# A change to a kernel

A Trainium2 kernel in Tile. Each change is traced through the code before it is run; then its result is given, and at the end why.

## The inputs

From the reference program:

~~~python
D_MODEL = 1024
BATCH = 1
SEQ = 512
DEPTH = 2
MLA_HEADS = 8
MLA_NOPE = 64
MLA_ROPE = 32
MLA_V = 64
Q_LORA = 384
KV_LORA = 256
ROPE_BASE = 10000.0
DSA_HEADS = 8
DSA_DIM = 64
IDX_HEADS = 8
IDX_DIM = 32
TOPK_MAX = 256
D_MIX = MLA_HEADS * MLA_V + DSA_HEADS * DSA_DIM
N_EXPERTS = 16
N_GROUPS = 4
EXPERTS_PER_GROUP = N_EXPERTS // N_GROUPS
TOP_K_EXPERTS = 2
GROUP_SCORE_K = 2
D_FF_EXPERT = 512
ALPHA = (2.0 * DEPTH) ** 0.25
BETA = (8.0 * DEPTH) ** -0.25
Q_BLOCK = 128
LN_EPS = 1e-5
RMS_EPS = 1e-6
SPLIT_SIZES = (Q_LORA, KV_LORA, MLA_ROPE, DSA_HEADS * DSA_DIM, DSA_DIM, DSA_DIM,
               IDX_HEADS * IDX_DIM, IDX_DIM, IDX_HEADS)
SPLIT_POINTS = tuple(int(v) for v in np.cumsum(SPLIT_SIZES)[:-1])
IN_COLS = int(sum(SPLIT_SIZES))
DSA_V_START = int(sum(SPLIT_SIZES[:5]))
kernel_name = 'hybrid_mla_dsa_grouped_moe_deepnorm'
_drawn_inputs = setup_inputs
def setup_inputs(seed: int = 0) -> dict:
    key = jax.random.key(seed)
    ks = jax.random.split(key, 20)
    f32 = jnp.float32
    nrm = lambda k, shape, s: jax.random.normal(k, shape, f32) * s
    col_scale = np.ones((IN_COLS,), np.float32)
    col_scale[DSA_V_START:DSA_V_START + DSA_DIM] = BETA
    w_in = nrm(ks[1], (DEPTH, D_MODEL, IN_COLS), D_MODEL ** -0.5) * jnp.asarray(col_scale)
    return {
        'x': jax.random.normal(ks[0], (BATCH, SEQ, D_MODEL), f32),
        'w_in': w_in,
        'q_norm_g': 1.0 + nrm(ks[2], (DEPTH, Q_LORA), 0.02),
        'w_q_up': nrm(ks[3], (DEPTH, Q_LORA, MLA_HEADS * (MLA_NOPE + MLA_ROPE)), Q_LORA ** -0.5),
        'kv_norm_g': 1.0 + nrm(ks[4], (DEPTH, KV_LORA), 0.02),
        'w_uk': nrm(ks[5], (DEPTH, KV_LORA, MLA_HEADS * MLA_NOPE), KV_LORA ** -0.5),
        'w_uv': nrm(ks[6], (DEPTH, KV_LORA, MLA_HEADS * MLA_V), BETA * KV_LORA ** -0.5),
        'w_o': nrm(ks[7], (DEPTH, D_MIX, D_MODEL), BETA * D_MIX ** -0.5),
        'ln1_g': 1.0 + nrm(ks[8], (DEPTH, D_MODEL), 0.02),
        'ln1_b': nrm(ks[9], (DEPTH, D_MODEL), 0.02),
        'router_w': nrm(ks[10], (D_MODEL, N_EXPERTS), D_MODEL ** -0.5),
        'router_bias': nrm(ks[11], (N_EXPERTS,), 0.01),
        'w_gate': nrm(ks[12], (DEPTH, N_EXPERTS, D_MODEL, D_FF_EXPERT), BETA * D_MODEL ** -0.5),
        'w_up': nrm(ks[13], (DEPTH, N_EXPERTS, D_MODEL, D_FF_EXPERT), BETA * D_MODEL ** -0.5),
        'w_down': nrm(ks[14], (DEPTH, N_EXPERTS, D_FF_EXPERT, D_MODEL), BETA * D_FF_EXPERT ** -0.5),
        'ln2_g': 1.0 + nrm(ks[15], (DEPTH, D_MODEL), 0.02),
        'ln2_b': nrm(ks[16], (DEPTH, D_MODEL), 0.02),
    }
def setup_inputs(seed=0):
    import zlib
    import numpy as np
    out = dict(_drawn_inputs(seed))
    spreads = {}
    factors = {'q_norm_g': 8.0, 'kv_norm_g': 8.0, 'router_bias': 3.895}
    for name, (base, spread) in spreads.items():
        noise = np.random.default_rng([zlib.crc32(name.encode()), seed]).standard_normal(out[name].shape)
        drawn = base * np.exp(spread * noise) if base else spread * noise
        out[name] = __import__('jax').numpy.asarray(drawn.astype(out[name].dtype))
    for name, factor in factors.items():
        out[name] = (out[name] * factor).astype(out[name].dtype)
    return out
~~~

## The kernel

This version passes the check below. Parts that the changes do not touch are left out, as marked.

~~~python
import numpy as np
from contextlib import ExitStack
import concourse.bass as bass
import concourse.tile as tile
from concourse import mybir
from concourse._compat import with_exitstack
F32 = mybir.dt.float32
BF = mybir.dt.bfloat16
F16 = mybir.dt.float16
F32R = mybir.dt.float32r
I32 = mybir.dt.int32
AF = mybir.ActivationFunctionType
OP = mybir.AluOpType
AX = mybir.AxisListType
L, T, D = 2, 512, 1024
NT = T // 128
NE, FF = 16, 512
ALPHA = (2.0 * L) ** 0.25
CAP = 128
BIG = 1e30
NU4, NX1, NU5, NBIG, NHL = 9, 4, 3, 12, 4
POOL_EVERY = 4
LOWER = 1500
NJ = 3
LATE = NE - NJ
QAT = 0
LAG = 2
AHEAD = 5
HEADS = "m0 m1d0 m2d1 m3d2 d3"
SC_MLA = 96.0 ** -0.5
SC_IDX = 32.0 ** -0.5
SC_IW = 8.0 ** -0.5
T_S, T_IQ, T_DKV, T_KVA, T_QA, T_DQ = 0, 1, 3, 4, 6, 9
N_COLT = 13
_C = {}
# ... lines 36 to 40 left out
NCONST = _off
NKEEP = _C["rkr"][0]
def make_rows():
    t = np.arange(128)[:, None] + 128 * np.arange(NT)[None, :]
    rows = np.stack([t - 1024, 2 * t - 1024], axis=1)[..., None].repeat(NE, -1).reshape(128, 2 * NT * NE)
    return np.concatenate([rows, np.broadcast_to(np.arange(128)[None, :] + 1, (128, 128))], axis=1)
def make_consts():
    c = np.zeros((128, NCONST), np.float32)
    def put(name, a):
        o, w = _C[name]
        c[:, o:o + w] = a
# ... lines 52 to 59 left out
    put("gw", np.broadcast_to(np.tile(4.0 - np.arange(4), 4)[None], (128, 16)))
# ... lines 61 to 63 left out
def make_angles():
    half = 16
    inv = (np.float32(10000.0) ** (-np.arange(half, dtype=np.float32) / np.float32(half))).astype(np.float32)
    ang = (np.arange(T, dtype=np.float32)[None, :] * inv[:, None]).astype(np.float32)
    cos = np.cos(ang).astype(np.float32)
    sin = np.sin(ang).astype(np.float32)
    cos2 = np.concatenate([cos, cos])
    sin2 = np.concatenate([-sin, sin])
    base = np.arange(128)[:, None] - (np.arange(512)[None, :] - 384)
    parts = (np.concatenate([cos2, sin2, cos2, sin2]), np.where(base >= 0, 0.0, BIG).astype(mybir.dt.np(BF)),
             base.astype(np.float16))
    return np.concatenate([np.ascontiguousarray(a).view(np.float32) for a in parts], axis=1)
@with_exitstack
def block_kernel(ctx, tc, xT0, x0, win, wqk, wuv, wo, gvec, lnp, rw, rb, wgu, wdn, consts, angles, stripd, rowsd, out):
    nc = tc.nc
    PS = bass.MemoryType.PSUM
    cst = ctx.enter_context(tc.tile_pool(name="cst", bufs=1))
    big = ctx.enter_context(tc.tile_pool(name="big", bufs=NBIG))
    hlp = ctx.enter_context(tc.tile_pool(name="hlp", bufs=NHL))
    sl = ctx.enter_context(tc.tile_pool(name="sl", bufs=1))
    sm = ctx.enter_context(tc.tile_pool(name="sm", bufs=2))
    psp = ctx.enter_context(tc.tile_pool(name="psp", bufs=1, space=PS))
    drm = ctx.enter_context(tc.tile_pool(name="drm", bufs=1, space=bass.MemoryType.DRAM))
    cn = cst.tile([128, NKEEP], F32, name="cn")
    strip = cst.tile([128, 256], BF, name="strip")
    gv = cst.tile([128, L, 21], F32, name="gv")
    rwt = cst.tile([128, 8, NE], F32, name="rwt")
    rbt = cst.tile([128, NE], F32, name="rbt")
    rvs = cst.tile([128, 2 * NT * NE + 128], F16, name="rvs")
    rv = rvs[:, :2 * NT * NE].rearrange("p (c m) -> p c m", c=2)
    slot = rvs[:, 2 * NT * NE:]
    def C(name, a=0, b=None):
        o, w = _C[name]
        return cn[:, o + a:o + (w if b is None else b)]
    ident = C("id")
    def load_consts():
        nc.sync.dma_start(gv, gvec)
        nc.sync.dma_start(cn, consts[:, :NKEEP])
        nc.sync.dma_start(strip, stripd)
        nc.sync.dma_start(rwt, rw)
        nc.sync.dma_start(rvs, rowsd)
        nc.sync.dma_start(rbt, bass.AP(tensor=rb.tensor, offset=rb.offset, ap=[[0, 128], [1, NE]]))
        nc.vector.tensor_scalar(rbt, rbt, 0.5, None, op0=OP.add)
    def u4(name, dt=F32):
        return sl.tile([128, 1024], dt, name=name, tag="u4", bufs=NU4)
    def x4(name, dt=F32):
        return sl.tile([128, 1024], dt, name=name, tag="x4", bufs=NX1)
    def u4p(name, dt=F32):
        t = u4(name, dt)
        return t[:, :512], t[:, 512:]
    def x4p(name, dt=F32):
        t = x4(name, dt)
        return t[:, :512], t[:, 512:]
    def u5(name):
        return sl.tile([128, 1280], F32, name=name, tag="u5", bufs=NU5)
    def h2(name, dt=F32):
        return sl.tile([128, 512], dt, name=name, tag="h2", bufs=2)
    def ps(tag):
        return psp.tile([128, 512], F32, name=tag, bufs={"mm": 4, "tr": 2, "pv": 2}[tag])
    def bigt(dt=F32):
        return big.tile([128, 2048], dt, name="big")
    nlo = [0]
    def split(hi, lo, src, eng=None):
        i = nc.scalar.copy(hi, src).ins
        (eng or nc.vector).tensor_sub(lo, src, hi.bitcast(F32))
        return i
    def copy_rows(out, src):
        nc.sync.dma_start(out.bitcast(F32), src.bitcast(F32))
    def granule(raw, g, eng=None, tile=None):
        if eng is None:
            nlo[0] += 1
            eng = nc.gpsimd if nlo[0] % POOL_EVERY == 0 else nc.vector
        t = hlp.tile([128, 2, 1024], F32R, name="hl") if tile is None else tile
        split(t[:, 0], t[:, 1], raw[:, g * 1024:(g + 1) * 1024], eng)
        return t[:, 0], t[:, 1]
    mhalf = cst.tile([128, 8], F32, name="mhalf")
    nc.vector.memset(mhalf, -0.5)
    def rsqrt(v, n, tag):
        y = sm.tile([128, n], F32, name=tag + "y")
        return y, nc.gpsimd.tensor_tensor(y, v, mhalf[:, :n], op=OP.pow).ins
    def transpose4(src, c0, tag="tr"):
        p = ps(tag)
        for k in range(4):
            last_T[0] = nc.tensor.transpose(p[:, k * 128:(k + 1) * 128], src[:, c0 + k * 128:c0 + (k + 1) * 128],
                                            ident).ins
        return p
    last_T = [None]
    def warm(n, tile, after):
        with tc.issue_after(after):
            for _ in range(2 * n):
                after = nc.tensor.matmul(tile[:, :256], strip[:, :128], strip, start=True, stop=True).ins
        return after
    last_load, last_mask = [None], [None]
    def ln_param(l, k, r):
        with tc.issue_after(last_load[0]):
            t, a = u4("lnp"), lnp[l, k]
            last_load[0] = nc.sync.dma_start(t, bass.AP(tensor=a.tensor, offset=a.offset, ap=[[0, 128], [1, D]])).ins
            r.append(t)
    xdr = [drm.tile([T, D], F32, name=f"xdr{l}") for l in range(L)]
    ydr = [drm.tile([2 * T, D], F32, name=f"ydr{l}") for l in range(L)]
    iqd = drm.tile([2, 2, 128, 384], F32, name="iqd")
    x1d = drm.tile([T, D], F32, name="x1d")
    def mm3(p, wh, wl, xh, xl, first, last):
        n = len(wh)
        for k in range(n):
            nc.tensor.matmul(p, wh[k], xh[k], start=(first and k == 0), stop=False)
            nc.tensor.matmul(p, wh[k], xl[k], start=False, stop=False)
        for k in range(n):
            nc.tensor.matmul(p, wl[k], xh[k], start=False, stop=(last and k == n - 1))
    def load_win(l, s, wraw):
        w = bigt()
        n = min(2, N_COLT - 2 * s) * 1024
        last_load[0] = nc.sync.dma_start(w[:, :n], win[l, :, 2 * s * 1024:2 * s * 1024 + n]).ins
        wraw[s] = w
    def attention(l, xh, xl, wraw, first, rest, x_dram):
        xh, xl = ([t.rearrange("p (k t) -> p k t", k=4) for t in x] for x in (xh, xl))
        def raw(s):
            for i in range(s + 1):
                if i not in wraw:
                    load_win(l, i, wraw)
            return wraw[s]
# ... lines 185 to 202 left out
        def weights(ct, eng=None):
            w = granule(raw(ct // 2), ct % 2, eng or (nc.gpsimd if ct >= 3 else None))
            if ct + AHEAD < N_COLT:
                raw((ct + AHEAD) // 2)
            return w
        def project(p, w, ts, jj=(0, 1, 2), end=2):
            for j in jj:
                for k in range(8):
                    x = (xl if j == 2 else xh)[k // 4][:, k % 4, ts]
                    nc.tensor.matmul(p[:, ts], w[j == 1][:, k * 128:(k + 1) * 128], x, start=(j + k == 0),
                                     stop=(j == end and k == 7))
        ke, ko = x4p("ke")
        at = u4("at")
# ... lines 216 to 225 left out
        S, SR = u4p("S")
# ... lines 227 to 253 left out
        dvt = sm.tile([128, NT, 128], F16, name="oh").rearrange("p a b -> p (a b)").bitcast(F32).rearrange("p (a b) -> p a b", a=NT)
        iwt = sm.tile([128, NT, 8], F32, name="iwt", bufs=1)
# ... lines 256 to 260 left out
        DD3 = sm.tile([128, 128], F32, name="dd3", bufs=1)
        DD = [[C("d0")], [DDt[:, 0:256]], [DDt[:, 256:640]], [DDt[:, 640:1024], DD3]]
        kvg = u4p("kvg")
        sqk = u4p("sqk")
        def latents(i):
            p = proj(T_KVA + i)
            nc.scalar.activation(kvg[i], p, AF.Copy, scale=gv[:, l, 3 + i:4 + i])
            nc.scalar.activation(sqk[i], p, AF.Square)
        KVA_AT = ((1,0), (3,0))
        for i in range(1, NT):
# ... lines 271 to 293 left out
            for _ in range(16):
                m8 = sm.tile([128, 8], F32, name="m8")
# ... lines 296 to 329 left out
        for i in range(4):
# ... lines 331 to 339 left out
            if i == 0:
                p = ps("pv")
# ... lines 342 to 346 left out
                ms = sm.tile([128, 8], F32, name="ms")
# ... lines 348 to 354 left out
                    p = ps("pv")
# ... lines 356 to 382 left out
        def wq(h, k):
            j = 3 * h + k
            if j // 8 == len(wqu):
                wqu.append(granule(wqs[(j // 8 + 1) // 2], (j // 8 + 1) % 2, nc.gpsimd))
            return [t[:, j % 8 * 128:(j % 8 + 1) * 128] for t in wqu[j // 8]]
        ch, cl = ([bigt(F32R).rearrange("p (k t) -> p k t", k=8) for _ in range(2)] for _ in range(2))
        pta, ptb = bigt(), bigt()
        PTS = [[(pta, 0), (pta, 512), (pta, 896), (pta, 1152)],
# ... lines 391 to 393 left out
        PO = [0, 128, 384, 768]
        def softmax_T(score, mask):
# ... lines 396 to 398 left out
            mn = sm.tile([128, NT], F32, name="mn")
            su = sm.tile([128, NT], F32, name="su")
            P = u5("P")
# ... lines 402 to 409 left out
            rc = sm.tile([128, NT], F32, name="rc")
# ... lines 411 to 416 left out
                p = ps("tr")
# ... lines 418 to 422 left out
        def pv(*heads):
            for kb in range(NT):
                for n, (p, (pt, _), val, s, _) in enumerate(heads):
                    i = nc.tensor.matmul(p[s * 64:(s + 1) * 64, kb * 128:], val(kb), pt[kb],
                                         start=(kb == 0), stop=(kb == NT - 1), skip_group_check=True).ins
                    if n == 0:
                        tc.add_manual_dep(i, heads[1][1][1][kb].name,
# ... lines 430 to 437 left out
        def queries(hp):
            qs[hp] = u4p("q")
            for s in range(2):
                p = ps("mm")
                mm3(p, *zip(*(wq(2 * hp + s, k) for k in range(3))), *zip(*qg), True, True)
                nc.vector.tensor_mul(qs[hp][s], p, cto if s else cte)
# ... lines 444 to 449 left out
            po = ps("pv")
# ... lines 451 to 454 left out
                def score(p, i, n):
                    nc.tensor.matmul(p[:, :n], q[:, i * 128:(i + 1) * 128], kk[:, :n], start=True, stop=True)
# ... lines 457 to 459 left out
            po = ps("pv")
            for s in order:
                h = 2 * hp + s
                def score(p, i, n):
                    q = dqs[hp // 2][:, hp % 2 * 2 + s, i * 128:(i + 1) * 128]
                    n = max(n, 256)
                    nc.tensor.matmul(p[:, :n], q, kh[:, :n], start=True, stop=False)
                    nc.tensor.matmul(p[:, :n], q, kl[:, :n], start=False, stop=True)
# ... lines 468 to 507 left out
        for j in range(2):
            nc.gpsimd.tensor_tensor(wgb[:, :, j, :], rwt,
                                    gv[:, l, 5 + 8 * j:13 + 8 * j][:, :, None].to_broadcast([128, 8, NE]), op=OP.mult)
        p = ps("pv")
        for k in range(8):
            nc.tensor.matmul(p[:, :2 * NE], C("ones"), wgb[:, k], start=(k == 0), stop=(k == 7))
        c01 = sm.tile([128, 2 * NE], F32, name="c01", bufs=1)
        nc.scalar.copy(c01, p[:, :2 * NE])
        R = route_tiles()
        lg = sm.tile([128, NT * NE], F32, name="lg", bufs=1)
        zs = [u4("z") for _ in range(NT)]
        for t in range(2):
            nc.sync.dma_start(zs[t], x_dram[t * 128:(t + 1) * 128, :])
        pre = {("gu", 0): load_gu(l, 0), "x1": []}
        gr, pp = {}, {}
        def mix(t, k, ii=(0, 1)):
            if k == 0:
                pp[t] = [ps("mm"), ps("mm")]
            if t % 2 == 0:
                gr[t // 2, k] = granule(wos[k // 2], k % 2)
            wh, wl = gr[t // 2, k]
            xa, xb = (x[t // 2][:, k, t % 2 * 128:(t % 2 + 1) * 128] for x in (ch, cl))
            for x, w, first, last in ((xa, wh, k == 0, False), (xa, wl, False, False), (xb, wh, False, k == 7)):
                for i in ii:
                    R["pe"] = nc.tensor.matmul(pp[t][i], x, w[:, i * 512:(i + 1) * 512], start=first, stop=last).ins
        xts, pls, sums = {}, {}, {}
        def residual(t, i):
            if i == 0:
                xts[t], pls[t], sums[t] = u4p("xt"), ps("pv"), sm.tile([128, 2, 6], F32, name="lns")
            zi = zs[t][:, i * 512:(i + 1) * 512]
            nc.vector.scalar_tensor_tensor(zi, zi, ALPHA, pp[t][i], op0=OP.mult, op1=OP.add)
            nc.vector.bn_stats(sums[t][:, i], zi)
        def turn(t, i):
            nc.scalar.copy(xts[t][i], transpose4(zs[t], 512 * i))
        def logits(t, i):
            for k in range(4 * i, 4 * i + 4):
                R["pe"] = nc.tensor.matmul(pls[t][:, :NE], xts[t][i][:, (k % 4) * 128:(k % 4 + 1) * 128],
                                           wgb[:, k, 0, :], start=(k == 0), stop=(k == 7)).ins
        def half(t, i):
            residual(t, i)
            turn(t, i)
            logits(t, i)
        mvs, rss = {}, {}
        def moments(t):
            mv = mvs[t] = sm.tile([128, 2], F32, name="lnm")
            nc.vector.bn_aggr(mv, sums[t].rearrange("p a b -> p (a b)"))
            v = sm.tile([128, 1], F32, name="lnv")
            i = nc.vector.tensor_scalar(v, mv[:, 1:2], 1e-5, None, op0=OP.add).ins
            rss[t], _ = rsqrt(v, 1, "ln")
            return i
        def centre(t):
            x1 = x4("x1")
            pre["x1"].append(x1)
            nc.vector.scalar_tensor_tensor(x1, zs[t], mvs[t][:, 0:1], g, op0=OP.subtract, op1=OP.mult)
        def scores(t):
            lt, m = lg[:, t * NE:(t + 1) * NE], mvs[t][:, 0:1]
            nc.vector.scalar_tensor_tensor(lt, c01[:, :NE], m, pls[t][:, :NE], op0=OP.mult, op1=OP.subtract)
            return nc.vector.scalar_tensor_tensor(lt, lt, rss[t], c01[:, NE:], op0=OP.mult, op1=OP.subtract).ins
        def scaled(t, a, b_):
            c = slice(a * 512, b_ * 512)
            x1 = pre["x1"][t]
            nc.vector.scalar_tensor_tensor(x1[:, c], x1[:, c], rss[t], b[:, c], op0=OP.mult, op1=OP.add)
            if b_ == 2:
                (nc.sync if t == NT - 1 else nc.scalar).dma_start(xdr[l][t * 128:(t + 1) * 128, :], x1)
        def norm(t):
            with tc.issue_after(moments(t)):
                centre(t)
                i = scores(t)
            with tc.issue_after(i):
                scaled(t, 0, 2)
        def places(t):
            if t == 0:
                pre["oh"] = h2("oh0")
            nc.vector.tensor_scalar(pre["oh"][:, t * 128:(t + 1) * 128], slot, R["pos"][:, t * NE:t * NE + 1], None,
                                    op0=OP.is_equal)
        def gather(t, i):
            for k in range(4):
                nc.tensor.matmul(pre["xT"][i][:, k * 128:(k + 1) * 128],
                                 pre["x1"][t][:, i * 512 + k * 128:i * 512 + (k + 1) * 128],
                                 pre["oh"][:, t * 128:(t + 1) * 128], start=(t == 0 and k == 0),
                                 stop=(t == NT - 1 and k == 3), skip_group_check=True)
        pre["g0"] = []
        def first(k, tile=None):
            pre["g0"].append(granule(pre["gu", 0][k // 2], k % 2, nc.vector, tile))
        for s in range(16):
            if s >= LAG:
                t, k = 2 * ((s - LAG) // 8) + 1, (s - LAG) % 8
                mix(t, k)
                if t == 1 and k == 7:
                    half(1, 0)
                    half(1, 1)
                    norm(1)
                    nc.sync.dma_start(zs[3], x_dram[3 * 128:, :])
                    pre["gu", 1] = load_gu(l, 1)
                    pre["xg"] = xg_tile(), xg_tile()
                    route(R, lg, 0, 2)
                    places(0)
                    places(1)
            t, k = 2 * (s // 8), s % 8
            mix(t, k)
            if k == 7 and t == 0:
                half(0, 0)
                half(0, 1)
                norm(0)
                nc.sync.dma_start(zs[2], x_dram[2 * 128:3 * 128, :])
        pre["wd", 0] = load_wd(l, 0)
        for k in range(2):
            first(k, bigt(F32R).rearrange("p (a b) -> p a b", a=2))
        half(2, 0)
        half(2, 1)
        E = mybir.EngineType
        with tc.manual_schedule(engines={E.DVE, E.Activation, E.PE}):
            moments(2)
            centre(2)
            for i in range(2):
                for k in range(8 - LAG, 8):
                    mix(3, k, (i,))
                if i == 0:
                    residual(3, 0)
                    scores(2)
                    scaled(2, 0, 1)
            pre["xT"] = ps("mm"), ps("mm")
            turn(3, 0)
            residual(3, 1)
            R["warm"] = ps("tr")
            warm(2, R["warm"], last_T[0])
            moments(3)
            turn(3, 1)
            logits(3, 0)
            centre(3)
            gather(0, 0)
            logits(3, 1)
            scores(3)
            first(2)
            scaled(2, 1, 2)
            gather(0, 1)
            gather(1, 0)
            gather(1, 1)
            route(R, lg, 2, 4, lambda: (warm(2, R["warm"], R["pe"]), scaled(3, 0, 1)))
            places(2)
            places(3)
            route_count(R)
            scaled(3, 1, 2)
            gather(2, 0)
            gather(3, 0)
            gather(2, 1)
            gather(3, 1)
        return R, pre
    def xg_tile():
        t = u5("xg")[:, :D]
        with tc.issue_after(last_mask[0].ins):
            nc.gpsimd.memset(t, 0.0)
        return t
    def load_gu(l, e, part=None, after=None):
        ws = []
        for k in range(4) if part is None else (part,):
            w = bigt()
            i = nc.sync.dma_start(w, wgu[l, e, :, 2048 * k:2048 * (k + 1)]).ins
            if after is not None:
                tc.add_manual_dep(i, after.name, mybir.DependencyInfo(mybir.DependencyClass.Sync,
                                                                      mybir.DependencyReason.DATA),
                                  reason="small transfers first")
            ws.append(w)
        return ws if part is None else ws[0]
    def load_wd(l, e):
        ws = []
        for k in range(2):
            w = bigt()
            last_load[0] = nc.sync.dma_start(w, wdn[l, e, :, 2048 * k:2048 * (k + 1)]).ins
            ws.append(w)
        return ws
    def route_tiles():
        W = NT * NE
        R = {n: sm.tile([128, W], F32, name="r_" + n, bufs=1) for n in ("pos", "gm")}
        R["a2"] = sm.tile([128, W], F16, name="r_a2", bufs=1)
        R["sel"] = sm.tile([128, W], BF, name="r_sel", bufs=1)
        R["gates"] = sm.tile([128, 2 * NT], F32, name="r_gates", bufs=1)
        R["cmi"] = sm.tile([128, 1], I32, name="r_cmi", bufs=1)
        R["rv"] = sm.tile([128, NT * NE, 2], F16, name="r_rv", bufs=1)
# ... lines 687 to 691 left out
    def route(R, lg, ta, tb, while_placing=lambda: None):
        n = tb - ta
        W = n * NE
        cs = slice(ta * NE, tb * NE)
        def st(m=W):
            t = R["scr"][:, R["o"]:R["o"] + m]
            R["o"] += m
            return t
        def tok(t):
            return t.rearrange("p (t e) -> p t e", t=n)
        def v4(t):
            return t.rearrange("p (g a b) -> p g a b", a=4, b=4)
        def v16(t):
            return t.rearrange("p (g a) -> p g a", a=16)
        G = 4 * n
        gm = R["gm"][:, cs]
        sel = R["sel"][:, cs]
        bia = st()
        nc.scalar.activation(gm, lg[:, cs], AF.Tanh, scale=-0.5)
        nc.vector.scalar_tensor_tensor(tok(bia), tok(gm), 0.5, rbt[:, None, :].to_broadcast([128, n, NE]),
                                       op0=OP.mult, op1=OP.add)
        b4 = bia.rearrange("p (g j) -> p g j", j=4)
        pr = st(G * 6).rearrange("p (g j) -> p g j", j=6)
        nc.vector.tensor_add(pr[:, :, 0:3], b4[:, :, 0:3], b4[:, :, 1:4])
        nc.vector.tensor_add(pr[:, :, 3:5], b4[:, :, 0:2], b4[:, :, 2:4])
        nc.vector.tensor_add(pr[:, :, 5:6], b4[:, :, 0:1], b4[:, :, 3:4])
        gs = st(G)
        nc.vector.reduce_max(gs, pr, axis=AX.X)
        gs4 = gs.rearrange("p (t g) -> p t g", t=n)
        mx = st(n)
        nc.vector.reduce_max(mx, gs4, axis=AX.X)
        ge = st(G)
        ge4 = ge.rearrange("p (t g) -> p t g", t=n)
        nc.vector.tensor_tensor(ge4, gs4, mx[:, :, None].to_broadcast([128, n, 4]), op=OP.is_equal)
        nc.vector.tensor_mul(ge, ge, C("gw", 0, G))
        nc.vector.reduce_max(mx, ge4, axis=AX.X)
        nc.vector.tensor_tensor(ge4, ge4, mx[:, :, None].to_broadcast([128, n, 4]), op=OP.is_equal)
        t1, t2 = st(4 * W), st(4 * W)
        lt = C("lt")[:, None, :].to_broadcast([128, G, 16])
        bj = b4[:, :, :, None].to_broadcast([128, G, 4, 4])
        bi = b4[:, :, None, :].to_broadcast([128, G, 4, 4])
        nc.vector.tensor_tensor(v4(t1), bi, bj, op=OP.is_ge)
        nc.vector.tensor_tensor(v4(t2), bi, bj, op=OP.is_gt)
        nc.vector.tensor_mul(v16(t1), v16(t1), lt)
        nc.vector.tensor_max(t1, t1, t2)
        rk = st()
        nc.vector.reduce_sum(rk, t1.rearrange("p (a b) -> p a b", b=4), axis=AX.X)
        nc.vector.scalar_tensor_tensor(sel.rearrange("p (g j) -> p g j", j=4), rk.rearrange("p (g j) -> p g j", j=4),
                                       1.5, ge[:, :, None].to_broadcast([128, G, 4]), op0=OP.is_lt, op1=OP.mult)
        pc = ps("pv")
        for t in range(ta, tb):
            o = (t - ta) * NE
            for u in range(t + 1):
                R["pe"] = nc.tensor.matmul(pc[:, o:o + NE], strip[:, 128:256] if u < t else strip[:, 0:128],
                                           R["sel"][:, u * NE:(u + 1) * NE], start=(u == 0), stop=(u == t)).ins
        while_placing()
        nc.vector.tensor_mul(R["pos"][:, cs], pc[:, :W], sel)
        R["t1"] = t1
    def route_count(R):
        cm = sm.tile([128, 2], F32, name="cs")
        nc.vector.reduce_max(cm[:, 0:1], R["pos"], axis=AX.X)
        pm = ps("tr")
        nc.tensor.transpose(pm[0:1, 0:128], cm[:, 0:1], ident)
        nc.vector.reduce_max(cm[0:1, 1:2], pm[0:1, 0:128], axis=AX.X)
        nc.vector.tensor_copy(R["cmi"][0:1], cm[0:1, 1:2])
    def second(a2, t1, sel):
        s4 = sel.rearrange("p (g j) -> p g j", j=4)
        nc.vector.tensor_tensor(t1.rearrange("p (g a b) -> p g a b", a=4, b=4),
                                s4[:, :, None, :].to_broadcast([128, 16, 4, 4]),
                                s4[:, :, :, None].to_broadcast([128, 16, 4, 4]), op=OP.mult)
        t16 = t1.rearrange("p (g a) -> p g a", a=16)
        nc.vector.tensor_mul(t16, t16, C("lt")[:, None, :].to_broadcast([128, 16, 16]))
        with nc.allow_low_precision(reason="a count up to 4"):
            nc.vector.reduce_sum(a2, t1.rearrange("p (a b) -> p a b", b=4), axis=AX.X)
    def route_rest(R):
        W = NT * NE
        sel, gm, a2 = R["sel"], R["gm"], R["a2"]
        scr = u4("route2")
        t1, ws = scr[:, :4 * W], scr[:, 4 * W:4 * W + NT]
        def tok(t):
            return t.rearrange("p (t e) -> p t e", t=NT)
        second(a2, t1, sel)
        nc.vector.tensor_add(R["rv"][:, :, 1], rv[:, 1], a2)
        nc.vector.tensor_scalar(gm, gm, 0.5, 0.5, op0=OP.mult, op1=OP.add)
        nc.vector.tensor_mul(gm, gm, sel)
        nc.vector.reduce_sum(ws, tok(gm), axis=AX.X)
        nc.vector.reciprocal(ws, ws)
        nc.vector.scalar_tensor_tensor(tok(gm), tok(gm), 1.0 / ALPHA, ws[:, :, None].to_broadcast([128, NT, NE]),
                                       op0=OP.mult, op1=OP.mult)
        t2 = scr[:, 5 * W:6 * W]
        nc.vector.tensor_mul(t1[:, :W], gm, a2)
        nc.vector.reduce_sum(R["gates"][:, NT:], tok(t1[:, :W]), axis=AX.X)
        nc.vector.tensor_sub(t2, gm, t1[:, :W])
        nc.vector.reduce_sum(R["gates"][:, :NT], tok(t2), axis=AX.X)
    def silu_mul(h, pg, pu):
        nc.scalar.activation(h, pg, AF.Silu)
        nc.vector.tensor_mul(h, h, pu)
    def ffn_plain(l, e, xg):
        def piece(w, k):
            t = u4("wp")
            nc.sync.dma_start(t, w[l, bass.ds(e, 1), :, k * 1024:(k + 1) * 1024].rearrange("o p m -> p (o m)"))
            return t
        xt = u4p("xt")
# ... lines 795 to 805 left out
        py = [ps("pv"), ps("pv")]
# ... lines 807 to 813 left out
    def experts(l, r, pre):
        scat = []
        st = {}
        def listed(e):
            oh = sm.tile([128, NT, 128], F16, name="oh")
            for t in range(NT):
                nc.vector.tensor_scalar(oh[:, t, :], slot, r["pos"][:, t * NE + e:t * NE + e + 1], None,
                                        op0=OP.is_equal)
            ii = sm.tile([128, 2], I32, name="ii", bufs=6)
            st.setdefault(e, {}).update(xg=pre["xg"][e % 2], ii=ii, oh=oh)
        def fetch(e):
            listed(e)
            index(e, 0, 1 if e < 2 else 2)
            return nc.gpsimd.indirect_dma_start(out=st[e]["xg"], out_offset=None, in_=xdr[l],
                                                in_offset=bass.IndirectOffsetOnAxis(ap=st[e]["ii"][:, 0:1], axis=0),
                                                bounds_check=T - 1, oob_is_err=False).ins
        def both(f, g):
            return lambda: (f(), g())
        def index(e, a, b):
            p = ps("mm")[:, :b - a]
            for t in range(NT):
                c = t * NE + e
                m = rv[:, 0, c:c + 1] if b == 1 else r["rv"][:, c, a:b]
                st[e]["pe"] = nc.tensor.matmul(p, st[e]["oh"][:, t, :], m, start=(t == 0), stop=(t == NT - 1)).ins
            st[e]["i"] = nc.vector.tensor_scalar(st[e]["ii"][:, a:b], p, 1024.0, None, op0=OP.add).ins
        def rows_T(e, i):
            if i == 0:
                st[e]["x"] = u4("xh", F32R), u4("xl", F32R)
            xh, xl = st[e]["x"]
            p = transpose4(st[e]["xg"], 512 * i) if e else pre["xT"][i]
            st[e]["c"] = split(xh[:, i * 512:(i + 1) * 512], xl[:, i * 512:(i + 1) * 512], p)
        def gate_up(e, between):
            xh, xl = st[e]["x"]
            pg, pu = ps("mm"), ps("mm")
# ... lines 848 to 862 left out
        def h_T(e):
            p = transpose4(st[e]["h"], 0)
            hh, hl = u4p("hT", F32R)
            r["anchor"] = split(hh, hl, p)
            st[e]["hT"] = (hh, hl)
        def down(e, between=None):
            hh, hl = st[e]["hT"]
            py = [ps("mm" if e == NE - 1 else "pv") for _ in range(2)]
# ... lines 871 to 879 left out
            if e >= LATE:
                y = bigt(F32R).rearrange("p (a b) -> p a b", a=2)
                gs = st[e]["gs"]
                def parts():
                    for i in range(2):
                        yh, yl = (y[:, j, i * 512:(i + 1) * 512] for j in range(2))
                        nc.scalar.activation(yh, py[i], AF.Copy, scale=gs)
                        nc.vector.scalar_tensor_tensor(yl, py[i], gs, yh.bitcast(F32), op0=OP.mult, op1=OP.subtract)
                r["y"].append(y)
                return parts() if e < NE - 1 else parts
            y = u4("y")
            for i in range(2):
                nc.scalar.copy(y[:, i * 512:(i + 1) * 512], py[i])
            scatter(e, y)
        def scatter(e, y):
            s = nc.gpsimd.indirect_dma_start(out=ydr[l], in_=y, in_offset=None,
                                             out_offset=bass.IndirectOffsetOnAxis(ap=st[e]["ii"][:, 1:2], axis=0),
                                             bounds_check=2 * T - 1, oob_is_err=False)
            for o in scat:
                tc.declare_no_dep(s.ins, o.ins, reason="rows of other tokens")
            scat.append(s)
        def late_rows(e):
            if (e - LATE) % 2 == 0:
                r["ohT"] += u4p("ohT", F32R)
            ohT, of = r["ohT"][e - LATE], h2("of")
            nc.gpsimd.tensor_copy(of, st[e]["oh"].rearrange("p a b -> p (a b)"))
            nc.scalar.copy(ohT, transpose4(of, 0))
            p = ps("pv")
            for t in range(NT):
                nc.tensor.matmul(p[:, 0:1], of[:, t * 128:(t + 1) * 128], r["gm"][:, t * NE + e:t * NE + e + 1],
                                 start=(t == 0), stop=(t == NT - 1))
            gs = sm.tile([128, 1], F32, name="gs")
            nc.vector.tensor_copy(gs, p[:, 0:1])
            st[e]["gs"] = gs
        fetch(1)
        with tc.manual_schedule(engines={mybir.EngineType.SP}):
            overflow(l, r)
            pre["gu", 2] = load_gu(l, 2)
        st[0] = {}
        rows_T(0, 0)
        rows_T(0, 1)
        for e in range(NE):
            between = {}
            if e:
                between[2] = lambda: h_T(e - 1)
            if e + 1 < NE:
                between[5] = lambda: rows_T(e + 1, 0)
                between[6] = lambda: rows_T(e + 1, 1)
            if LATE - 1 <= e < NE - 1:
                between[3] = lambda: late_rows(e + 1)
            if e == 0:
                between[4] = lambda: (route_rest(r), index(1, 1, 2))
                between[6] = both(between[6], lambda: (listed(0), index(0, 1, 2)))
                between[7] = lambda: fetch(2)
            if e == 1:
                between[4] = lambda: fetch(3)
            if e and e + 3 < NE:
                between[7] = lambda: fetch(e + 3)
            gate_up(e, between)
            if e:
                down(e - 1, (lambda: h_T(e)) if e == NE - 1 else None)
            if e + 1 < NE and ("wd", e + 1) not in pre:
                pre["wd", e + 1] = load_wd(l, e + 1)
            if e + 3 < NE:
                pre["gu", e + 3] = load_gu(l, e + 3)
        y_parts = down(NE - 1)
        r["ys"], pre["win"], ln = [], {}, []
        for t in range(NT):
            r["ys"].append(load_y(l, t))
            if t == (1 if l + 1 < L else 2):
                ln_param(l, 2, ln)
# ... lines 951 to 954 left out
    def overflow(l, r):
        cnt = nc.values_load(r["cmi"][0:1, 0:1], min_val=0, max_val=T,
                             skip_runtime_bounds_check_because="a count of at most T tokens")
        od = drm.tile([NE, 128, NT], F32, name=f"od{l}")
        with tc.If(cnt > CAP):
            W = NT * NE
            scr = u4("oscr")
            ov, de = scr[:, :W], scr[:, W:2 * W]
            om = scr[:, 2 * W:3 * W].rearrange("p (e m) -> p e m", e=NE)
            nc.vector.tensor_scalar(ov, r["pos"], float(CAP) + 0.5, None, op0=OP.is_gt)
            d3 = de.rearrange("p (t e) -> p t e", t=NT)
            a2 = scr[:, 3 * W:4 * W]
            second(a2, scr[:, 4 * W:8 * W], r["sel"])
            nc.vector.tensor_add(d3, a2.rearrange("p (t e) -> p t e", t=NT),
                                 C("tok2")[:, :, None].to_broadcast([128, NT, NE]))
            nc.vector.tensor_scalar(de, de, -4096.0, None, op0=OP.add)
            nc.vector.tensor_mul(de, de, ov)
            nc.vector.tensor_scalar(de, de, 4096.0, None, op0=OP.add)
            nc.vector.tensor_copy(om, de.rearrange("p (t e) -> p e t", t=NT))
            nc.sync.dma_start(od.rearrange("e p m -> p e m"), om)
            with tc.For_i(0, NE, 1) as e:
                oe = sm.tile([128, 1], F32, name="o_oe", bufs=1)
                with tc.For_i(0, NT, 1) as t:
                    nc.sync.dma_start(oe, od[bass.ds(e, 1), :, bass.ds(t, 1)].rearrange("o p m -> p (o m)"))
                    oi = sm.tile([128, 1], I32, name="o_oi", bufs=1)
                    nc.vector.tensor_copy(oi, oe)
                    xr = u4("xr")
                    nc.sync.dma_start(xr, xdr[l].rearrange("(t p) d -> t p d", p=128)[bass.ds(t, 1)].rearrange(
                        "o p d -> p (o d)"))
                    ffn_plain(l, e, xr)
                    nc.gpsimd.indirect_dma_start(out=ydr[l],
                                                 out_offset=bass.IndirectOffsetOnAxis(ap=oi, axis=0),
                                                 in_=xr, in_offset=None, bounds_check=2 * T - 1, oob_is_err=False)
    def load_y(l, t):
        y = bigt()
        with tc.issue_after(last_load[0]):
            last_load[0] = nc.sync.dma_start(y, ydr[l][2 * t * 128:2 * (t + 1) * 128, :].rearrange("(p a) d -> p (a d)", a=2)).ins
        return y
    def add_y(r, xs, t, a, two=False):
        y, ga = r["ys"][t][:, a * D:(a + 1) * D], r["gates"][:, a * NT + t:a * NT + t + 1]
        if two:
            nc.scalar.activation(y, y, AF.Copy, scale=ga)
            nc.gpsimd.tensor_add(xs[t], xs[t], y)
        else:
            nc.vector.scalar_tensor_tensor(xs[t], y, ga, xs[t], op0=OP.mult, op1=OP.add)
    def combine(l, r, y_parts, g, b, xs, win):
        last = l == L - 1
        xh, xl = ((None if last else [bigt(F32R), bigt(F32R)]) for _ in range(2))
        ys, pz, nm, va, rs, xt, ws = r["ys"], {}, {}, {}, {}, {}, {}
        def join(t, *ee):
            for e, i in ((e, i) for e in ee for i in range(2)):
                if e == 0:
                    pz[t, i] = ps("tr" if last and t == 2 else "pv" if t in (1, 2) else "mm")
                for j in range(2):
                    nc.tensor.matmul(pz[t, i], r["ohT"][e][:, t * 128:(t + 1) * 128],
                                     r["y"][e][:, j, i * 512:(i + 1) * 512], start=(e + j == 0),
                                     stop=(e == NJ - 1 and j == 1 and not (last and t == 3)))
        def mean(t):
            ss = sm.tile([128, 2], F32, name="cs")
            for i in range(2):
                zi = xs[t][:, i * 512:(i + 1) * 512]
                nc.vector.scalar_tensor_tensor(zi, pz[t, i], 1.0, zi, op0=OP.mult, op1=OP.add, accum_out=ss[:, i:i + 1])
            nm[t] = sm.tile([128, 1], F32, name="cnm")
            nc.vector.tensor_scalar(nm[t], ss[:, 0:1], ss[:, 1:2], -1.0 / D, op0=OP.add, op1=OP.mult)
            va[t] = sm.tile([128, 1], F32, name="cq")
            nc.scalar.activation(ys[t][:, :D], xs[t], AF.Square, bias=nm[t], accum_out=va[t])
        def var(t):
            v = sm.tile([128, 1], F32, name="cv")
            nc.vector.tensor_scalar(v, va[t], 1.0 / D, 1e-5 / ALPHA ** 2, op0=OP.mult, op1=OP.add)
            rs[t], _ = rsqrt(v, 1, "cl")
        def scale(t):
            nc.vector.scalar_tensor_tensor(xs[t], xs[t], nm[t], g, op0=OP.add, op1=OP.mult)
        def finish(t, i):
            c = slice(i * 512, (i + 1) * 512)
            z = xs[t][:, c]
            nc.vector.scalar_tensor_tensor(z, z, rs[t], b[:, c], op0=OP.mult, op1=OP.add)
            if last:
                store(t, c)
        def store(t, c=slice(0, D)):
            (nc.sync if last else nc.scalar).dma_start((out if last else x1d)[t * 128:(t + 1) * 128, c], xs[t][:, c])
        def parts(t, i):
            xt[t, i] = transpose4(xs[t], 512 * i, ("tr", "mm", "pv", "mm")[t]).rearrange("p (a b) -> p a b", a=4)
            nc.scalar.copy(cols(xh, t, i), xt[t, i])
        def cols(x, t, i):
            return x[i].rearrange("p (k t) -> p k t", k=4)[:, :, t * 128:(t + 1) * 128]
        def small(t, i):
            nc.vector.tensor_sub(cols(xl, t, i), xt[t, i], cols(xh, t, i).bitcast(F32))
        def copy_w(c):
            t = hlp.tile([128, 2, 1024], F32R, name="hl")
            src = win[c // 2][:, c % 2 * 1024:(c % 2 + 1) * 1024]
            nc.scalar.copy(t[:, 0], src)
            ws[c] = t[:, 0], t[:, 1], src
        def sub_w(c, eng=nc.vector):
            hi, lo, src = ws[c]
            eng.tensor_sub(lo, src, hi.bitcast(F32))
        def split_w(c, eng):
            copy_w(c)
            sub_w(c, eng)
        def gates_of(t):
            d = u4("dg")
            for a in range(2):
                ga = r["gates"][:, a * NT + t:a * NT + t + 1]
                nc.gpsimd.tensor_tensor(d[:, a * 128:(a + 1) * 128], ident, ga.to_broadcast([128, 128]), op=OP.mult)
            return d
        def join_y(t, d):
            for a in range(2):
                for i in range(2):
                    nc.tensor.matmul(pz[t, i], d[:, a * 128:(a + 1) * 128],
                                     ys[t][:, a * D + i * 512:a * D + (i + 1) * 512], start=False, stop=(a == 1))
        def normal(t):
            nr = sm.tile([128, 2], F32, name="cs")[:, 0:1]
            nc.vector.tensor_mul(nr, nm[t], rs[t])
            nc.scalar.activation(xs[t], xs[t], AF.Identity, bias=nr, scale=rs[t])
        def gain(t):
            nc.vector.tensor_mul(xs[t], xs[t], g)
            nc.gpsimd.tensor_add(xs[t], xs[t], b)
            store(t)
        E = mybir.EngineType
# ... lines 1073 to 1159 left out
        def rest():
            for u in range(2, 4):
                for i in range(2):
                    parts(u, i)
                for i in range(2):
                    small(u, i)
                store(u)
# ... lines 1167 to 1169 left out
    warmed = nc.tensor.matmul(ps("tr")[:, :256], strip[:, :128], strip, start=True, stop=True).ins
    warm(11, ps("tr"), warmed)
# ... lines 1172 to 1185 left out
        r, pre = attention(l, xh, xl, wraw, ws, rest, src)
# ... lines 1187 to 1213 left out
    gu = np.concatenate([a["w_gate"].reshape(L, NE, 8, 128, FF), a["w_up"].reshape(L, NE, 8, 128, FF)], axis=4)
# ... lines 1215 to 1232 left out
def kernel(**inputs):
# ... lines 1234 to 1237 left out
    args = [nc.dram_tensor(n, v.shape, mybir.dt.from_np(v.dtype), kind="ExternalInput").ap()
            for n, v in arrays.items()]
    args.append(nc.dram_tensor("out_0_dram", (1, T, D), F32, kind="ExternalOutput").ap()
# ... lines 1241 to 1246 left out
~~~

## The check

Each version is built for the chip and then run in the instruction-level simulator with its race detector on. The run must end, and the outputs must be finite and agree with the reference within bounds. A version can fail by a data race, a semaphore race, a deadlock, NaN or inf, wrong values, a read of memory that it has not written, or a refusal by the build. The simulator fills memory that was never written with NaN and refuses most reads of bytes that still belong to an earlier tile. Tile gives a tile its slot at its first write; tiles of one tag take their slots in the order in which the code first writes them, while other ready work may be reordered; a deadlock over slots is found when the kernel is built.

## Change 1, to the kernel above

~~~diff
--- before.py
+++ after.py
@@ -531,12 +531,14 @@
                 for i in ii:
                     R["pe"] = nc.tensor.matmul(pp[t][i], x, w[:, i * 512:(i + 1) * 512], start=first, stop=last).ins
         xts, pls, sums = {}, {}, {}
-        def residual(t, i):
+        def residual(t, i, stats=True):
             if i == 0:
                 xts[t], pls[t], sums[t] = u4p("xt"), ps("pv"), sm.tile([128, 2, 6], F32, name="lns")
             zi = zs[t][:, i * 512:(i + 1) * 512]
-            nc.vector.scalar_tensor_tensor(zi, zi, ALPHA, pp[t][i], op0=OP.mult, op1=OP.add)
-            nc.vector.bn_stats(sums[t][:, i], zi)
+            nc.vector.scalar_tensor_tensor(zi, zi, ALPHA, pp[t][i], op0=OP.mult, op1=OP.add,
+                                           accum_out=None if stats else sums[t][:, i, 0:1])
+            if stats:
+                nc.vector.bn_stats(sums[t][:, i], zi)
         def turn(t, i):
             nc.scalar.copy(xts[t][i], transpose4(zs[t], 512 * i))
         def logits(t, i):
@@ -549,16 +551,25 @@
             logits(t, i)
         mvs, rss = {}, {}
         def moments(t):
-            mv = mvs[t] = sm.tile([128, 2], F32, name="lnm")
-            nc.vector.bn_aggr(mv, sums[t].rearrange("p a b -> p (a b)"))
+            mvs[t] = sm.tile([128, 2], F32, name="lnm")
+            nc.vector.bn_aggr(mvs[t], sums[t].rearrange("p a b -> p (a b)"))
+            return inverse(t, 1.0)
+        def squares(t):
+            m = mvs[t] = sm.tile([128, 2], F32, name="lnm")
+            nc.vector.tensor_scalar(m[:, 0:1], sums[t][:, 0, 0:1], sums[t][:, 1, 0:1], 1.0 / D, op0=OP.add, op1=OP.mult)
+            pre["x1"].append(x4("x1"))
+            nc.scalar.activation(pre["x1"][t], zs[t], AF.Square, bias=m[:, 0:1], scale=-1.0, accum_out=m[:, 1:2])
+        def inverse(t, c):
             v = sm.tile([128, 1], F32, name="lnv")
-            i = nc.vector.tensor_scalar(v, mv[:, 1:2], 1e-5, None, op0=OP.add).ins
+            i = nc.vector.tensor_scalar(v, mvs[t][:, 1:2], c, 1e-5, op0=OP.mult, op1=OP.add).ins
             rss[t], _ = rsqrt(v, 1, "ln")
             return i
-        def centre(t):
-            x1 = x4("x1")
-            pre["x1"].append(x1)
-            nc.vector.scalar_tensor_tensor(x1, zs[t], mvs[t][:, 0:1], g, op0=OP.subtract, op1=OP.mult)
+        def centre(t, a=0, b_=2):
+            if t == len(pre["x1"]):
+                pre["x1"].append(x4("x1"))
+            c = slice(a * 512, b_ * 512)
+            nc.vector.scalar_tensor_tensor(pre["x1"][t][:, c], zs[t][:, c], mvs[t][:, 0:1], g[:, c], op0=OP.subtract,
+                                           op1=OP.mult)
         def scores(t):
             lt, m = lg[:, t * NE:(t + 1) * NE], mvs[t][:, 0:1]
             nc.vector.scalar_tensor_tensor(lt, c01[:, :NE], m, pls[t][:, :NE], op0=OP.mult, op1=OP.subtract)
@@ -587,8 +598,13 @@
                                  pre["oh"][:, t * 128:(t + 1) * 128], start=(t == 0 and k == 0),
                                  stop=(t == NT - 1 and k == 3), skip_group_check=True)
         pre["g0"] = []
-        def first(k, tile=None):
-            pre["g0"].append(granule(pre["gu", 0][k // 2], k % 2, nc.vector, tile))
+        def first_hi(k):
+            t = bigt(F32R).rearrange("p (a b) -> p a b", a=2) if k < 2 else hlp.tile([128, 2, 1024], F32R, name="hl")
+            nc.scalar.copy(t[:, 0], pre["gu", 0][k // 2][:, k % 2 * 1024:(k % 2 + 1) * 1024])
+            pre["g0"].append((t[:, 0], t[:, 1]))
+        def first_lo(k):
+            hi, lo = pre["g0"][k]
+            nc.vector.tensor_sub(lo, pre["gu", 0][k // 2][:, k % 2 * 1024:(k % 2 + 1) * 1024], hi.bitcast(F32))
         for s in range(16):
             if s >= LAG:
                 t, k = 2 * ((s - LAG) // 8) + 1, (s - LAG) % 8
@@ -611,47 +627,59 @@
                 norm(0)
                 nc.sync.dma_start(zs[2], x_dram[2 * 128:3 * 128, :])
         pre["wd", 0] = load_wd(l, 0)
-        for k in range(2):
-            first(k, bigt(F32R).rearrange("p (a b) -> p a b", a=2))
-        half(2, 0)
-        half(2, 1)
         E = mybir.EngineType
         with tc.manual_schedule(engines={E.DVE, E.Activation, E.PE}):
-            moments(2)
-            centre(2)
-            for i in range(2):
-                for k in range(8 - LAG, 8):
-                    mix(3, k, (i,))
-                if i == 0:
-                    residual(3, 0)
-                    scores(2)
-                    scaled(2, 0, 1)
+            for k in range(2):
+                first_hi(k)
+                first_lo(k)
+            residual(2, 0, False)
+            residual(2, 1, False)
+            squares(2)
+            for k in range(8 - LAG, 8):
+                mix(3, k, (0,))
+            turn(2, 0)
+            turn(2, 1)
             pre["xT"] = ps("mm"), ps("mm")
+            residual(3, 0)
+            inverse(2, 1.0 / D)
+            centre(2, 0, 1)
+            for k in range(8 - LAG, 8):
+                mix(3, k, (1,))
+            residual(3, 1)
+            moments(3)
+            centre(2, 1, 2)
             turn(3, 0)
-            residual(3, 1)
+            logits(2, 0)
+            logits(2, 1)
             R["warm"] = ps("tr")
-            warm(2, R["warm"], last_T[0])
-            moments(3)
             turn(3, 1)
             logits(3, 0)
-            centre(3)
             gather(0, 0)
             logits(3, 1)
+            scores(2)
+            centre(3, 0, 1)
             scores(3)
-            first(2)
-            scaled(2, 1, 2)
+            first_hi(2)
+            centre(3, 1, 2)
             gather(0, 1)
             gather(1, 0)
             gather(1, 1)
-            route(R, lg, 2, 4, lambda: (warm(2, R["warm"], R["pe"]), scaled(3, 0, 1)))
+            warm(6, R["warm"], R["pe"])
+            route(R, lg, 2, 4, lambda: scaled(2, 0, 1))
+            first_hi(3)
             places(2)
             places(3)
-            route_count(R)
+            cm = route_count(R)
+            scaled(2, 1, 2)
+            scaled(3, 0, 1)
             scaled(3, 1, 2)
             gather(2, 0)
+            gather(2, 1)
+            cm()
             gather(3, 0)
-            gather(2, 1)
             gather(3, 1)
+            first_lo(2)
+            first_lo(3)
         return R, pre
     def xg_tile():
         t = u5("xg")[:, :D]
@@ -750,10 +778,12 @@
     def route_count(R):
         cm = sm.tile([128, 2], F32, name="cs")
         nc.vector.reduce_max(cm[:, 0:1], R["pos"], axis=AX.X)
-        pm = ps("tr")
-        nc.tensor.transpose(pm[0:1, 0:128], cm[:, 0:1], ident)
-        nc.vector.reduce_max(cm[0:1, 1:2], pm[0:1, 0:128], axis=AX.X)
-        nc.vector.tensor_copy(R["cmi"][0:1], cm[0:1, 1:2])
+        def over_tokens():
+            pm = ps("tr")
+            nc.tensor.transpose(pm[0:1, 0:128], cm[:, 0:1], ident)
+            nc.vector.reduce_max(cm[0:1, 1:2], pm[0:1, 0:128], axis=AX.X)
+            nc.vector.tensor_copy(R["cmi"][0:1], cm[0:1, 1:2])
+        return over_tokens
     def second(a2, t1, sel):
         s4 = sel.rearrange("p (g j) -> p g j", j=4)
         nc.vector.tensor_tensor(t1.rearrange("p (g a b) -> p g a b", a=4, b=4),
@@ -923,14 +953,14 @@
             if e:
                 between[2] = lambda: h_T(e - 1)
             if e + 1 < NE:
-                between[5] = lambda: rows_T(e + 1, 0)
-                between[6] = lambda: rows_T(e + 1, 1)
+                between[5 if e else 6] = lambda: rows_T(e + 1, 0)
+                between[6 if e else 7] = lambda: rows_T(e + 1, 1)
             if LATE - 1 <= e < NE - 1:
                 between[3] = lambda: late_rows(e + 1)
             if e == 0:
                 between[4] = lambda: (route_rest(r), index(1, 1, 2))
-                between[6] = both(between[6], lambda: (listed(0), index(0, 1, 2)))
-                between[7] = lambda: fetch(2)
+                between[6] = both(lambda: (listed(0), index(0, 1, 2)), between[6])
+                between[7] = both(lambda: fetch(2), between[7])
             if e == 1:
                 between[4] = lambda: fetch(3)
             if e and e + 3 < NE:
~~~

### Trace

1. Hunks in order.
 - `residual` gains `stats`. With `False`, DVE writes the sum to `sums[t][:, i, 0:1]` through `accum_out` and skips `bn_stats`.
 - `moments` is split into `moments` and `inverse(t, c)`. `squares` is new: ACT Square into an `x4` tile, with a bias and an `accum_out` in `lnm`. `centre` takes column halves.
 - `first` becomes `first_hi` (ACT) and `first_lo` (DVE). Tags are `big` for k < 2 and `hl` for k = 2 and 3.
 - The manual block is reordered. The two `big` splits and the residuals and turns of tile 2 move inside it, so that `mix(3, k, (1,))` now stands behind `turn(2, *)` in the block's order, and `xT` and `R["warm"]` move. `first_hi(3)` and `first_lo(3)` are added.
 - `route_count` returns a closure that holds its PSUM `tr` part.
 - `experts`: for e = 0, `rows_T(1, *)` moves to places 6 and 7, behind `listed(0)` and `fetch(2)` respectively.

2. `residual(2, i, False)`. It writes z = ALPHA*z + pp in place and puts the sum in columns (i, 0) of `lns`. `squares` reads `sums[t][:, 0, 0:1]` and `sums[t][:, 1, 0:1]`, which are both written. No `bn_aggr` follows for t = 2, so the ten unwritten columns are never read. All operands are fp32; the only PSUM input is `pp[t][i]`. Closed.

3. `squares(2)` arithmetic. m0 = (s0 + s1)/1024. ACT computes (m0 - z)^2, summed into `m[:, 1:2]`, which is D times the variance. `inverse(2, 1.0 / D)` gives v = var + 1e-5. For t = 3, `moments` uses `inverse(t, 1.0)`, the old formula. The Square output in `pre["x1"][2]` is later overwritten by `centre(2, 0, 1)` and `centre(2, 1, 2)`. In `centre`, t = 2 differs from `len(pre["x1"])` = 3, so the existing tile is used; for t = 3 the length is 3 and a new one is appended. Each half is written before `scaled` and `gather` read it. Closed.

4. PSUM `mm`, 4 slots. At the block's start `pp[2]` and `pp[3]` hold all four. `pre["xT"]` needs the two of `pp[2]`, last read by `residual(2, 1, False)`, which precedes. Its first write is `gather(0, 0)`. Does PE wait on something behind it? Not for this tag, as long as `residual(2, *)` can run.

5. PSUM `tr`, 2 slots. `turn(2,0)`, `turn(2,1)` and `turn(3,0)` rotate. `R["warm"]` is created without a write and is first written by `warm(6, ...)`, after `turn(3,1)`. The closure's `pm` comes after that. ACT copies release the earlier ones. `pv`: `pls[2]`, `pls[3]`, then `pc` in `route`, whose slot frees after `scores(2)`, placed earlier. Closed.

6. `big`, tag with `NBIG` = 12 slots of [128, 2048]. Which tiles are live at `first_hi(0)`?
 - `pre["gu", 0]`: 4 tiles. `first_hi(0)` itself reads tile 0, and the other pieces are for later k.
 - `pre["gu", 1]`: 4 tiles, loaded at s = 9 (t = 1, k = 7), for expert 1.
 - `pre["wd", 0]`: 2 tiles, written just before the block, for `down(0)`.
 - `ch[1]` and `cl[1]`: 2 tiles, since `ch, cl` are built from two `bigt(F32R)` each and `mix` reads `x[t // 2]`.
 The sum is 4 + 4 + 2 + 2 = 12. The dead ones are `ch[0]` and `cl[0]` (last read by `mix(1, 7)` at s = 9) and the four `wos` tiles (last read by `granule(wos[3], 1)` at s = 15). These six slots are exactly what `gu1` (4) and `wd0` (2) take. `first_hi(0)` asks for a thirteenth.

7. Which release can serve it? Tiles of a tag are first written in code order, so `gu1` and `wd0` come before it. `gu0[0]` frees only after `first_hi(1)` and `first_lo(1)`. `gu1` and `wd0` are for the experts, which come after the block. That leaves `ch[1]` and `cl[1]`. Their last readers: for tile 3 the loop gets only to `mix(3, 5)`, at s = 15, because s - LAG = 13. `mix(3, 6)` and `mix(3, 7)` are in the block, first `(0,)`, then `(1,)`. Both halves read `ch[1][:, k, 128:256]` and `cl[1]`. So the slot frees only once `mix(3, 7, (1,))` is done.

8. Does `mix(3, 7, (1,))` wait on `first_hi(0)`? The block is `tc.manual_schedule(engines={E.DVE, E.Activation, E.PE})`, taken as holding these engines to the written order.
 - ACT: `first_hi(0)` is first and writes `t[:, 0]` of the new `big` tile.
 - DVE: `first_lo(0)` reads that high part (`hi.bitcast(F32)`) and stands before `residual(2, 0, False)`.
 - PE: `mix(3, 6..7, (0,))`, then `turn(2, 0)`, whose transposes read `zs[2]` as written by `residual(2, 0, False)`, and only then `mix(3, 6..7, (1,))`.
 The chain is: `first_hi(0)` needs the release by `mix(3, 7, (1,))`; that stands behind `turn(2, 0)`; that needs `residual(2, 0, False)`; that stands behind `first_lo(0)`; that needs `first_hi(0)`. It is a closed cycle.

9. Could the earlier version show that a slot is free after all? There `first(k, bigt(...))` had the same count, also 13 with `ch[1]` live. But it stood outside the manual block, and nothing in the block read its result, so it could be placed after the last `mix(3, 7)`. `half(2, *)` was outside too, and PE reached both halves of `mix(3, ...)` without any tile from `first`. Its passing therefore fits the count. The reorder removes that freedom.

10. Could lines left out change the count? The hidden part before `mix` holds the `wos` loads, which are dead here. The twelve counted tiles all come from printed `bigt` calls in `load_gu`, `load_wd` and the `ch, cl` line. Any further hidden `big` tile would only add pressure. `gate_up` and `down` are partly left out, but they are the only consumers of `gu1` and `wd0` and come after the block.

11. Remaining places. `first_hi(2)` and `first_hi(3)` use `hl`, 4 slots: `gr[1, 6]` and `gr[1, 7]` are done by then, so two fit. The closure `cm()` writes `R["cmi"]` before `overflow` loads it. `rows_T(1, 0)` and `rows_T(1, 1)` still precede `gate_up(1)`. How `gate_up` uses four entries of `pre["g0"]` is left out.

12. Weighing. The arithmetic of the new variance, the PSUM rotations and the moved expert steps all close. The `big` tag does not: twelve slots are held, and the only ones able to free depend, through the fixed DVE and PE orders, on the very write that waits. The cycle is in the written order and holds on every schedule. The forecast is a slot deadlock, found while the kernel is built.

Verdict before the run: it deadlocks (chance of passing: 12 in 100).

### Result

The version deadlocked.

~~~text
DeadlockException: Deadlock detected!
Tile r_rv_7710 (needed by I-7711, InstTensorCopy from kernel.py::715) is waiting for a slot of tag 'r_rv' (without tag= or offset=, a tile's tag is its name) of pool 'sm' (bufs=1); all of that tag's slots are held by r_rv_2044.
Tile big_2421 (needed by I-2422, InstTensorCopy from kernel.py::603) is waiting for a slot of tag 'big' (without tag= or offset=, a tile's tag is its name) of pool 'big' (bufs=12); all of that tag's slots are held by big_2054, big_2056, big_2058, big_2060, big_2277, big_2279, big_2281, big_2283, big_2415, big_2417, big_990, big_992.
Tile oh_2863 (needed by I-2864, InstTensorScalarPtr from kernel.py::850) is waiting for a slot of tag 'oh' (without tag= or offset=, a tile's tag is its name) of pool 'sm' (bufs=2); all of that tag's slots are held by oh_2608, oh_2833.
If the tiles on a line above must be live at the same time, raise bufs= for their tag or give some of them another tag.
  line 1272, in kernel: with tile.TileContext(nc) as tc:
~~~

## Trying a fix

Step 8 found this cycle. `big_2421`, needed by I-2422 at line 603, is the tile of `first_hi(0)`; `bufs=12` matches step 6's count. The `r_rv_7710` and `oh_2863` lines look downstream. The splits must follow `mix(3, 7, (1,))`, which releases `ch[1]` and `cl[1]`.

~~~diff
--- before.py
+++ after.py
@@ -630,7 +630,4 @@
         E = mybir.EngineType
         with tc.manual_schedule(engines={E.DVE, E.Activation, E.PE}):
-            for k in range(2):
-                first_hi(k)
-                first_lo(k)
             residual(2, 0, False)
             residual(2, 1, False)
@@ -649,4 +646,7 @@
             moments(3)
             centre(2, 1, 2)
+            for k in range(2):
+                first_hi(k)
+                first_lo(k)
             turn(3, 0)
             logits(2, 0)
~~~

Both halves of `mix(3, 7)` now precede the splits, and PE reaches them through residuals of tile 2 that wait for no `big` tile. Two slots free, and exactly two are asked for. The entries of `pre["g0"]` keep their order. Remaining risks are the left-out `gate_up` with four such entries, and a hidden `u4` count, because `turn(3, 0)` precedes `logits(2, 1)`; PE does not wait for that copy there, so a pass is likely. Chance of passing: 85 in 100.

The patched version passed the check.

The run confirms that the moved splits get their slots and that four entries of `pre["g0"]` suit the left-out `gate_up`, at which the forecast guessed; the patched version was not run on a chip. The patch cures the cycle and gives up starting the splits ahead of tile 2's residuals. "The splits must follow" is too strong: placed before `load_wd(l, 0)`, they could, by step 6's count, take two slots of dead `wos` tiles.

## Why change 1 failed

The rule comes from the slot behaviour: tiles of a tag are first written in code order, and a slot frees only after its tile's last access. For a waiting tile, at least one slot must have a last access that does not wait, through the fixed engine orders and the data, for work that needs that tile. Before the change, `first(k, bigt(...))` and `half(2, *)` stood outside the block, so nothing on the way to `mix(3, 7, (1,))` needed a split.

On a chip. The build stops while the instructions are being ordered, so no program exists and nothing reaches a chip.

The trace in hindsight. Steps 6 to 8 decided it and hold: s = 9 gives `mix(1, 7)`, s = 15 gives `mix(3, 5)`, and 4 + 4 + 2 + 2 = 12. Step 8 rested on a guess, "taken as holding these engines to the written order"; the deadlock and the pass of the patched version both fit it. Step 6 inferred four `wos` tiles from `wos[k // 2]`, their loads being left out; the twelve holders fit. The failing build tested nothing of the arithmetic, PSUM or `gate_up` claims of steps 3, 5 and 11. The patched version's run, which kept those lines, agrees with them as far as one check goes.

To carry over. When work that takes new tiles is moved into a block with fixed engine order, count the tag's live tiles at each one's first write and, where they hold every slot, check that at least one of them has a last access that does not wait for that write through the fixed orders, the tag's order of first writes and the data. Other slots may free later: in the patched version `gu0[0]` still frees only after the splits.
